# A change to a kernel

A Trainium2 kernel in Tile for eight cores. Each change is traced through the code before it is run; then its result is given, and at the end why.

## The inputs

From the reference program:

~~~python
D_MODEL = 2048
BATCH = 1
SEQ = 512
DEPTH = 1
CTX_LEN = 256
GRID_W = 64
D_MIX = D_MODEL
GLA_HEADS = 4
GLA_DK = 128
GLA_DV = 256
GLA_KW = GLA_HEADS * GLA_DK
GLA_VW = GLA_HEADS * GLA_DV
GATE_RANK = 16
GATE_NORM = 16.0
CHUNK = 64
CONV_W = D_MIX - GLA_VW
CONV_K = 3
FFN_HIDDEN = -(-8 * D_MODEL // (3 * 256)) * 256
IN_COLS = 2 * GLA_KW + 2 * GLA_VW + 2 * GATE_RANK + 3 * CONV_W
EPS = 1e-6
kernel_name = "hymba_style_gla_shortconv_flow_block"
_drawn_inputs = setup_float32
def setup_float32(seed: int = 0) -> dict:
    key = jax.random.key(0)
    ks = jax.random.split(key, 24)
    nrm = lambda k, shape, s: jax.random.normal(k, shape, jnp.float32) * s
    D, L = D_MODEL, DEPTH
    return {
        "x": nrm(ks[0], (BATCH, SEQ, D), 1.0),
        "c": nrm(ks[1], (BATCH, D), 1.0),
        "ctx": nrm(ks[2], (BATCH, CTX_LEN, D), 1.0),
        "c_ctx": nrm(ks[3], (D,), 1.0),
        "w_mod": nrm(ks[4], (L, D, 6 * D), 0.5 * D ** -0.5),
        "b_mod": nrm(ks[5], (L, 6 * D), 0.01),
        "norm1_g": 1.0 + nrm(ks[6], (L, D), 0.05),
        "norm2_g": 1.0 + nrm(ks[7], (L, D), 0.05),
        "w_in": nrm(ks[8], (L, D, IN_COLS), D ** -0.5),
        "w_gate_f": nrm(ks[9], (L, GATE_RANK, GLA_KW), GATE_RANK ** -0.5),
        "b_gate_f": nrm(ks[10], (L, GLA_KW), 0.1),
        "w_gate_b": nrm(ks[11], (L, GATE_RANK, GLA_KW), GATE_RANK ** -0.5),
        "b_gate_b": nrm(ks[12], (L, GLA_KW), 0.1),
        "gla_norm_g": 1.0 + nrm(ks[13], (L, GLA_DV), 0.05),
        "conv_w": nrm(ks[14], (L, CONV_K, CONV_W), CONV_K ** -0.5),
        "w_out": nrm(ks[15], (L, D_MIX, D), D_MIX ** -0.5),
        "w_ffn_gate": nrm(ks[16], (L, D, FFN_HIDDEN), D ** -0.5),
        "w_ffn_up": nrm(ks[17], (L, D, FFN_HIDDEN), D ** -0.5),
        "w_ffn_down": nrm(ks[18], (L, FFN_HIDDEN, D), FFN_HIDDEN ** -0.5),
        "final_g": 1.0 + nrm(ks[19], (D,), 0.05),
    }
def setup_float32(seed=0):
    import zlib
    import numpy as np
    out = dict(_drawn_inputs(seed))
    spreads = {}
    factors = {'ctx': 3.25,
     'c_ctx': 4.959,
     'b_mod': 3.826,
     'norm2_g': 3.762,
     'w_gate_f': 3.641,
     'b_gate_f': 8.0,
     'w_gate_b': 3.18,
     'b_gate_b': 8.0,
     'gla_norm_g': 7.403}
    for name, (base, spread) in spreads.items():
        noise = np.random.default_rng([zlib.crc32(name.encode()), seed]).standard_normal(out[name].shape)
        drawn = base * np.exp(spread * noise) if base else spread * noise
        out[name] = __import__('jax').numpy.asarray(drawn.astype(out[name].dtype))
    for name, factor in factors.items():
        out[name] = (out[name] * factor).astype(out[name].dtype)
    return out
def setup_inputs():
    return {k: jnp.asarray(v).astype(jnp.bfloat16) for k, v in setup_float32(0).items()}
~~~

## The kernel

This version passes the check below. Lines that stand in the diff are not repeated here, as marked.

~~~python
import concourse.bass as bass
from concourse import mybir
AX = ("core_a", "core_b", "hbm")
G = [list(range(8))]
ACT = mybir.ActivationFunctionType
ALU = mybir.AluOpType
BF = mybir.dt.bfloat16
F32 = mybir.dt.float32
D = 2048
EPS = 1e-6
def input_shard_spec():
    return {
        "norm1_g": (None, AX),
        "norm2_g": (None, AX),
        "w_gate_f": (None, None, ("core_a", "core_b")),
        "b_gate_f": (None, ("core_a", "core_b")),
        "w_gate_b": (None, None, ("core_a", "core_b")),
        "b_gate_b": (None, ("core_a", "core_b")),
        "gla_norm_g": (None, "hbm"),
        "conv_w": (None, None, AX),
        "w_out": (None, None, AX),
        "w_ffn_down": (None, None, AX),
        "final_g": (AX,),
    }
def kernel(tc, ins, outs):
    nc = tc.nc
    V, S, T, GP, SP = nc.vector, nc.scalar, nc.tensor, nc.gpsimd, nc.sync
    KB = 1024
    pid = SP.partition_id()
    pidg = GP.partition_id()
    from contextlib import ExitStack
    with ExitStack() as es:
        ar = es.enter_context(tc.sbuf_pool(name="arena", bufs=1))
        ps = es.enter_context(tc.psum_pool(name="psum", bufs=8))
        region = {"M": [172 * KB, 195 * KB], "E": [195 * KB, 208 * KB - 32], "L": [195 * KB, 208 * KB - 32],
                  "C": [24 * KB, 32 * KB + 512], "A": [122 * KB, 148 * KB], "Z": [97 * KB, 100 * KB]}
        placed = {}
        def at(off, shape, dt, name, bufs=None):
            return ar.tile(shape, dt, name=name, tag=name, offset=off, bufs=bufs)
        def sb(shape, dt, name, bufs=1, r="M"):
            if name not in placed:
                n = 1
                for v_ in shape[1:]:
                    n *= v_
                n *= 4 if dt == F32 else 2
                n = (n + 31) // 32 * 32 * bufs
                placed[name] = region[r][0]
                region[r][0] += n
                assert region[r][0] <= region[r][1], (name, r, region)
            return at(placed[name], shape, dt, name, bufs)
        def pt(shape, dt=F32, name="ps"):
            return ps.tile(shape, dt, name=name, tag="ps")
        x_d = ins["x"].rearrange("o (t p) d -> p (o t) d", p=128)
        ctx_d = ins["ctx"].rearrange("o (t p) d -> p (o t) d", p=128)
        wm_d = ins["w_mod"].rearrange("o (k p) (g c) -> p (o k) g c", p=128, g=6)
        wi_d = ins["w_in"].rearrange("o (k p) c -> p (o k) c", p=128)
        wo_d = ins["w_out"].rearrange("o (k p) c -> p (o k) c", p=128)
        wg_d = ins["w_ffn_gate"].rearrange("o (k p) c -> p (o k) c", p=128)
# ... lines 59 to 131 stand in the diff
        GP.affine_select(out=maskf[:], in_=maskf[:], compare_op=ALU.is_ge, fill=0.0, base=0,
                         pattern=[[1, 128]], channel_multiplier=-1)
        GP.memset(maskf[0:64, 64:128], 0.0)
        GP.memset(maskb[:], 1.0)
        GP.affine_select(out=maskb[:], in_=maskb[:], compare_op=ALU.is_ge, fill=0.0, base=0,
                         pattern=[[-1, 128]], channel_multiplier=1)
        GP.memset(maskb[64:128, 0:64], 0.0)
# ... lines 139 to 156 stand in the diff
        V.reciprocal(ce[:], ce[:])
        cs = sb([32, 128], BF, "cs", r="E")
        V.tensor_mul(cs[:], ce[:], crow[:])
        pc = pt([128, 32], BF)
        T.transpose(pc[:], cs[:], ident[0:32, 0:32])
        csT = sb([128, 2, 16], BF, "csT")
        V.tensor_copy(csT[:], pc[:].rearrange("p (w k) -> p w k", w=2))
        pv = pt([128, 22], BF)
        T.transpose(pv[:], vrow[:], ident[0:22, 0:22])
        vec = sb([128, 22], F32, "vec")
        V.tensor_copy(vec[:], pv[:])
        bsc1 = sb([128, 2], F32, "bsc1")
        V.tensor_scalar_add(bsc1[:], vec[:, 2:4], 1.0)
        bsc2 = sb([128, 2], F32, "bsc2")
        V.tensor_scalar_add(bsc2[:], vec[:, 8:10], 1.0)
        nbg = sb([128, 2], F32, "nbg")
        V.tensor_scalar_mul(nbg[:], vec[:, 16:18], -1.0)
        pm = [[pt([128, 2], name="pm") for i in range(2)] for g in range(2)]
        for k in range(16):
            for g in range(2):
                for i in range(2):
                    T.matmul(pm[g][i][:], lhsT=wA[:, k, g, i * 128 : i * 128 + 128], rhs=csT[:, :, k],
                             start=k == 0, stop=k == 15)
# ... lines 180 to 223 stand in the diff
            pl = pt([32, 128], BF)
            T.transpose(pl[:], lg[:], ident[:])
            V.tensor_copy(lT[:, t * 128 : t * 128 + 128], pl[:])
# ... lines 227 to 233 stand in the diff
        for d in range(2):
            base = (100 + 11 * d) * KB
            for nm, off, w in [("zc", 0, 768), ("L", 3, 768), ("cum", 6, 768), ("eq", 9, 512)]:
                gla[d][nm] = at(base + off * KB, [128, w], F32, f"{nm}{d}")
            gla[d]["nla"], gla[d]["dd"], gla[d]["ekd"] = gla[d]["L"], gla[d]["zc"], gla[d]["zc"]
            gla[d]["suf"] = gla[d]["L"]
            gla[d]["ek"] = gla[d]["cum"] if d == 0 else gla[d]["L"]
            gla[d]["dec"] = sb([128, 12], F32, f"dec{d}")
        def gates(seg):
            c0, n = SEG[seg]
            sl = slice(c0, c0 + n)
            ch = n // 64
            for d in range(2):
                g = gla[d]
                p = pt([128, n])
                T.matmul(p[:], lhsT=wgt[:, d, :], rhs=lT[:, sl], start=True, stop=True)
                V.tensor_scalar(g["zc"][:, sl], p[:], nbg[:, d : d + 1], 40.0, ALU.add, ALU.min)
                S.activation(g["zc"][:, sl], g["zc"][:, sl], ACT.Exp)
                S.activation(g["L"][:, sl], g["zc"][:, sl], ACT.Ln, bias=1.0)
                V.scalar_tensor_tensor(g["nla"][:, sl], p[:], nbg[:, d : d + 1], g["L"][:, sl], ALU.add, ALU.max)
                V.tensor_tensor_scan(g["cum"][:, sl], smask[:, 0:n], g["nla"][:, sl], 0.0, ALU.mult, ALU.add)
                cu = g["cum"][:, sl].rearrange("p (c t) -> p c t", t=64)
                dd = g["dd"][:, sl]
                ddc = dd.rearrange("p (c t) -> p c t", t=64)
                last = cu[:, :, 63:64]
                S.activation(g["dec"][:, c0 // 64 : c0 // 64 + ch], last.rearrange("p c o -> p (c o)"), ACT.Exp,
                             scale=-1.0 / 16)
                lastb = last.to_broadcast([128, ch, 64])
                if d == 0:
                    V.tensor_tensor(ddc, cu, lastb, ALU.subtract)
                    S.activation(g["ekd"][:, sl], dd, ACT.Exp, scale=1.0 / 16)
                    src = g["cum"]
                else:
                    GP.tensor_tensor(dd, g["cum"][:, sl], g["nla"][:, sl], ALU.subtract)
                    if seg == 0:
                        V.tensor_tensor(g["suf"][:, 0:512].rearrange("p (c t) -> p c t", t=64), lastb, ddc, ALU.subtract)
                    S.activation(g["ekd"][:, sl], dd, ACT.Exp, scale=-1.0 / 16)
                    src = g["suf"]
                if seg == 0:
                    S.activation(g["eq"][:], src[:, 0:512], ACT.Exp, scale=-1.0 / 16)
                    S.activation(g["ek"][:, 0:512], src[:, 0:512], ACT.Exp, scale=1.0 / 16)
        kT = sb([128, 768], BF, "kT", r="A")
        qT = sb([128, 512], BF, "qT", r="A")
        qe = [sb([128, 512], BF, f"qe{d}", r="A") for d in range(2)]
        ke = [sb([128, 512], BF, f"ke{d}", r="A") for d in range(2)]
        kd = [sb([128, 768], BF, f"kd{d}", r="A") for d in range(2)]
        kdt = [sb([128, 6, 128], BF, f"kdt{d}", r="A") for d in range(2)]
# ... lines 281 to 287 stand in the diff
            S.copy(kT[:, sl], p[:])
            for d in range(2):
# ... lines 290 to 295 stand in the diff
                    T.transpose(pk[:, t, :], kd[d][:, c0 + t * 128 : c0 + t * 128 + 128], ident[:])
                V.tensor_copy(kdt[d][:, c0 // 128 : c0 // 128 + nt, :], pk[:])
                for e in range(2):
                    dp = pt([128, nt, 128])
                    b = e * 64
                    for t in range(nt):
                        dsp[d][c0 // 64 + 2 * t + e] = dp[:, t, :]
                        T.matmul(dp[:, t, :], lhsT=kdt[d][b : b + 64, c0 // 128 + t, :],
                                 rhs=v_sb[b : b + 64, c0 // 128 + t, :], start=True, stop=True)
        state = [None, None]
        seqs = ([8, 9, 10, 11] + list(range(8)), [11, 10, 9, 8] + list(range(7, -1, -1)))
        def recur(steps):
            for n in steps:
                for d in range(2):
                    c = seqs[d][n]
                    st = state[d]
                    if n >= 4:
                        S.copy(sprev[d][:, c, :], st[:])
                    if n == 11:
                        continue
                    new = sb([128, 128], F32, f"st{d}", bufs=3, r="A")
                    if st is None:
                        V.tensor_copy(new[:], dsp[d][c])
# ... lines 319 to 342 stand in the diff
                T.matmul(psc[:, t, :], lhsT=ke[d][:, t * 128 : t * 128 + 128], rhs=qe[d][:, t * 128 : t * 128 + 128],
                         start=True, stop=True)
# ... lines 345 to 357 stand in the diff
            for t in range(4):
                T.matmul(po[:, t * 128 : t * 128 + 128], lhsT=v_sb[:, t, :], rhs=scm[d][:, t, :], start=first,
                         stop=False, skip_group_check=True)
                first = False
        for n in range(8):
            for d in range(2):
                c = n if d == 0 else 7 - n
                T.matmul(po[:, c * 64 : c * 64 + 64], lhsT=sprev[d][:, c, :], rhs=qe[d][:, c * 64 : c * 64 + 64],
# ... lines 366 to 390 stand in the diff
                         yv[:].rearrange("p r w -> p (r w)")[:, h * 256 : h * 256 + 256])
        mo = [at((156 + 4 * h) * KB, [128, 8, 256], BF, f"mo{h}") for h in range(2)]
        mc = [at((164 + 4 * h) * KB, [128, 8, 256], BF, f"mc{h}") for h in range(2)]
        oss8 = sb([8, 512], F32, "oss8")
        def bcast(cc, i, dst, src, pat="R p f -> S p R f"):
            n = cc.remote_dma_broadcast_einops(dst, src, remote_sem=cc.sems[i], repeat=pat)
            cc.wait_inc(cc.sems[i], n, acquire=[dst])
        sh2a = sb([128, 8, 2], F32, "sh2a")
        sh2o = sb([128, 2], F32, "sh2o")
        pr = pt([128, 6])
        for g in range(3):
            for i in range(2):
                for k in range(16):
                    T.matmul(pr[:, g * 2 + i : g * 2 + i + 1], lhsT=wm3[:, k, g, i * 128 : i * 128 + 128],
                             rhs=csT[:, 0, k : k + 1], start=k == 0, stop=k == 15)
        gt1 = sb([128, 2], F32, "gt1")
        V.tensor_add(gt1[:], pr[:, 0:2], vec[:, 4:6])
        V.tensor_add(sh2o[:], pr[:, 2:4], vec[:, 6:8])
        s2 = sb([128, 2], F32, "s2")
        V.tensor_add(s2[:], pr[:, 4:6], bsc2[:])
        V.tensor_mul(s2[:], s2[:], vec[:, 14:16])
        with tc.collective(replica_groups=G, shared_outs=[oss8[:], mo[0][:], mo[1][:], mc[0][:], mc[1][:], sh2a[:]],
                           sems=6) as cc:
            bcast(cc, 0, oss8[:], oss[:], "R p f -> S (R p) f")
            bcast(cc, 1, mo[0][:], og[0][:])
            bcast(cc, 2, mo[1][:], og[1][:])
# ... lines 417 to 442 stand in the diff
            for t in range(4):
                T.transpose(p[:, t * 128 : t * 128 + 128], xown[:, t, i * 128 : i * 128 + 128], ident[:])
            V.tensor_copy(xT[:, i, :], p[:])
        xn = [sb([128, 2, 256], F32, f"xn{h}") for h in range(2)]
        mm = [sb([128, 2, 256], BF, f"mm{h}") for h in range(2)]
        ssr = [sb([1, 256], F32, f"ssr{h}") for h in range(2)]
        ss8 = [sb([8, 256], F32, f"ss8{h}") for h in range(2)]
        mall = [at((68 + 8 * h) * KB, [128, 8, 2, 256], BF, f"mall{h}") for h in range(2)]
        h2 = [at((84 + 8 * h) * KB, [128, 16, 256], BF, f"h2{h}") for h in range(2)]
        h2t = [at((156 + 4 * h) * KB, [128, 16, 128], BF, f"h2t{h}") for h in range(2)]
        def outproj(h):
            hs = slice(h * 256, h * 256 + 256)
            for R in range(8):
                V.tensor_mul(mo[h][:, R, :], mo[h][:, R, :], rb[R // 2][:, hs])
            p1 = pt([1, 256])
# ... lines 458 to 466 stand in the diff
                S.activation(xsq[:], xn[h][:, i, :], ACT.Square)
                T.matmul(p1[:], lhsT=onesb[:, 0:1], rhs=xsq[:], start=i == 0, stop=i == 1)
            S.copy(ssr[h][:], p1[:])
        outproj(0)
        outproj(1)
        with tc.collective(replica_groups=G, shared_outs=[t[:] for t in ss8 + mall], sems=4) as cc:
            for h in range(2):
# ... lines 474 to 481 stand in the diff
        fgb = sb([128, 256], F32, "fgb")
        xtok = at(168 * KB, [128, 4, 256], F32, "xtok")
        def late_small():
            p = pt([128, 256])
            for k in range(16):
                T.matmul(p[:], lhsT=csB[:, k, :], rhs=wgt2[:, k, :], start=k == 0, stop=False)
            T.matmul(p[:], lhsT=onesb[0:1, :], rhs=rows[:, 0, :], start=False, stop=True)
            S.copy(gt2b[:], p[:])
            p = pt([128, 256])
            T.matmul(p[:], lhsT=onesb[0:1, :], rhs=rows[:, 1, :], start=True, stop=True)
            S.copy(fgb[:], p[:])
            for t in range(4):
                p = pt([128, 256])
                for i in range(2):
# ... lines 496 to 506 stand in the diff
                V.tensor_scalar_add(h2[h][:, k, :], h2[h][:, k, :], sh2a[:, R, i : i + 1])
            GP.tensor_copy(h2t[h][:], h2[h][:, :, bass.ds((pidg % 2) * 128, 128)])
        acto = [sb([128, 5, 256], BF, f"acto{h}", r="L") for h in range(2)]
        actt = [sb([128, 128], BF, f"actt{h}", r="L") for h in range(2)]
        acta = [at(22 * h * KB, [128, 8, 5, 256], BF, f"acta{h}") for h in range(2)]
        actx = [at((22 * h + 20) * KB, [128, 8, 128], BF, f"actx{h}") for h in range(2)]
        def glu(o, pg_, pu_, n):
            sg = sb([128, 256], BF, "sg", bufs=3, r="L")
            S.activation(sg[:, 0:n], pg_[:], ACT.Silu)
            V.tensor_mul(o, pu_[:], sg[:, 0:n])
        def ffn_up(h, js):
            pgs = {j: pt([128, 256]) for j in js}
            pus = {j: pt([128, 256]) for j in js}
            for k in range(16):
                for j in js:
                    T.matmul(pgs[j][:], lhsT=wgm[:, k, j * 128 : j * 128 + 128], rhs=h2[h][:, k, :], start=k == 0, stop=k == 15)
                    T.matmul(pus[j][:], lhsT=wum[:, k, j * 128 : j * 128 + 128], rhs=h2[h][:, k, :], start=k == 0, stop=k == 15)
            for j in js:
                glu(acto[h][:, j, :], pgs[j], pus[j], 256)
        def ffn_tail(h):
            pg_, pu_ = pt([128, 128]), pt([128, 128])
            for k in range(16):
# ... lines 529 to 535 stand in the diff
        ffn_up(0, [4])
        ffn_tail(0)
        late_small()
        ffn_up(1, [0])
        ffn_up(1, [1])
        ffn_up(1, [2])
        ffn_up(1, [3])
        ffn_up(1, [4])
        ffn_tail(1)
        with tc.collective(replica_groups=G, shared_outs=[t[:] for t in acta + actx], sems=6) as cc:
            for h in range(2):
                bcast(cc, 3 * h, acta[h][:, :, 0:3, :], acto[h][:, 0:3, :], "R p j f -> S p R j f")
                bcast(cc, 3 * h + 1, acta[h][:, :, 3:5, :], acto[h][:, 3:5, :], "R p j f -> S p R j f")
                bcast(cc, 3 * h + 2, actx[h][:], actt[h][:])
        pay = [sb([128, 129], F32, f"pay{t}", r="L") for t in range(4)]
        yall = [at((100 + 5 * t) * KB, [128, 8, 129], F32, f"yall{t}") for t in range(4)]
        def down(t):
            h, ts = t // 2, slice((t % 2) * 128, (t % 2) * 128 + 128)
            p = pt([128, 256])
            n = 0
            for js in ([0, 1, 2], [3, 4]):
                for R in range(8):
                    for j in js:
                        T.matmul(p[:], lhsT=acta[h][:, R, j, ts], rhs=wd[:, R * 5 + j, :], start=n == 0, stop=False)
                        n += 1
            av = actx[h][:].rearrange("p (j e) t -> p j (e t)", e=2)
            for j in range(4):
                T.matmul(p[:], lhsT=av[:, j, ts], rhs=wd[:, 40 + j, :], start=False, stop=j == 3)
            y = sb([128, 256], F32, "y", bufs=2, r="L")
            V.tensor_mul(y[:], p[:], gt2b[:])
            V.tensor_add(y[:], y[:], xtok[:, t, :])
            V.tensor_mul(pay[t][:, 0:128].bitcast(BF), y[:], fgb[:])
            yj = sb([128, 256], BF, "yj", bufs=2, r="L")
            S.activation(yj[:], y[:], ACT.Square, accum_out=pay[t][:, 128:129])
        for t in range(4):
            down(t)
        with tc.collective(replica_groups=G, shared_outs=[t[:] for t in yall], sems=4) as cc:
            for t in range(4):
                bcast(cc, t, yall[t][:], pay[t][:])
        for t in range(4):
            r = sb([128, 1], F32, "rf", bufs=2)
            ssv = yall[t][:, :, 128:129].rearrange("p r o -> p (r o)")
            V.reduce_sum(r[:], ssv, axis=mybir.AxisListType.X)
            S.activation(r[:], r[:], ACT.Ln, scale=1.0 / D, bias=epsc[:])
            S.activation(r[:], r[:], ACT.Exp, scale=-0.5)
            ot = at((120 + 4 * t) * KB, [128, 8, 256], BF, f"ot{t}")
            V.tensor_scalar_mul(ot[:], yall[t][:].bitcast(BF)[:, :, 0:256], r[:])
            SP.dma_start(out=out_d[:, t, :], in_=ot[:].rearrange("p r c -> p (r c)"))
~~~

## The check

Each version is built for the chip and then run in the instruction-level simulator with its race detector on. The run must end, and the outputs must be finite and agree with the reference within bounds. A version can fail by a data race, a semaphore race, a deadlock, NaN or inf, wrong values, a read of memory that it has not written, or a refusal by the build. The simulator fills memory that was never written with NaN and refuses most reads of bytes that still belong to an earlier tile. Tile gives a tile its slot at its first write; tiles of one tag take their slots in the order in which the code first writes them, while other ready work may be reordered; a deadlock over slots is found when the kernel is built.

## Change 1, to the kernel above

~~~diff
--- before.py
+++ after.py
@@ -59,73 +59,58 @@
         wu_d = ins["w_ffn_up"].rearrange("o (k p) c -> p (o k) c", p=128)
         wd_d = ins["w_ffn_down"].rearrange("o (k p) c -> p (o k) c", p=128)
         out_d = outs[0].rearrange("o (t p) d -> p (o t) d", p=128)
+        hist = []
+        def ld(out, in_, after=None):
+            i = SP.dma_start(out=out, in_=in_)
+            if len(hist) >= 4:
+                tc.add_manual_dep(i.ins, hist[-4].ins.name, mybir.DependencyInfo(
+                    mybir.DependencyClass.Sync, mybir.DependencyReason.DATA), reason="window of loads")
+            if after is not None:
+                tc.add_manual_dep(i.ins, after.ins.name, mybir.DependencyInfo(
+                    mybir.DependencyClass.Sync, mybir.DependencyReason.DATA), reason="exchange first")
+            hist.append(i)
+            return i
+        S.preload_act_table_set("natural_log_exp_and_others")
+        wA = at(24 * KB, [128, 16, 2, 256], BF, "wA")
+        xr = at(40 * KB, [96, D], BF, "xr")
+        def load_wA(k0, k1):
+            for k in range(k0, k1, 4):
+                for g in range(2):
+                    SP.dma_start(out=wA[:, k : k + 4, g, :], in_=wm_d[:, k : k + 4, g, bass.ds(pid * 256, 256)])
+        SP.dma_start(out=xr[0:64, :], in_=ins["x"].rearrange("o t d -> (o t) d")[bass.ds(pid * 64, 64), :])
+        SP.dma_start(out=xr[64:96, :], in_=ins["ctx"].rearrange("o t d -> (o t) d")[bass.ds(pid * 32, 32), :])
+        load_wA(0, 8)
         crow = sb([32, 128], BF, "crow")
         SP.dma_start(out=crow[0:16, :], in_=ins["c"].rearrange("o (k q) -> (o k) q", q=128))
         SP.dma_start(out=crow[16:32, :], in_=ins["c_ctx"].rearrange("(k q) -> k q", q=128))
         vrow = sb([22, 128], BF, "vrow")
-        S.dma_start(out=vrow[12:14, :], in_=ins["norm1_g"].rearrange("o (i q) -> (o i) q", q=128))
-        S.dma_start(out=vrow[14:16, :], in_=ins["norm2_g"].rearrange("o (i q) -> (o i) q", q=128))
-        S.dma_start(out=vrow[16:17, :], in_=ins["b_gate_f"][:, :])
-        S.dma_start(out=vrow[17:18, :], in_=ins["b_gate_b"][:, :])
-        S.dma_start(out=vrow[18:19, :], in_=ins["gla_norm_g"][:, :])
-        S.dma_start(out=vrow[19:22, :], in_=ins["conv_w"].rearrange("o j c -> (o j) c"))
-        wgt = sb([32, 2, 128], BF, "wgt")
-        V.memset(wgt[:], 0.0)
-        S.dma_start(out=wgt[0:16, 0, :], in_=ins["w_gate_f"].rearrange("o r c -> (o r) c"))
-        S.dma_start(out=wgt[16:32, 1, :], in_=ins["w_gate_b"].rearrange("o r c -> (o r) c"))
-        SP.dma_start(
-            out=vrow[0:12, :].rearrange("(g i) q -> g i q", g=6) if False else vrow[0:12, :],
-            in_=ins["b_mod"].rearrange("o (g r i q) -> (o g) r i q", g=6, r=8, i=2)[:, bass.ds(pid, 1)].rearrange(
-                "g r i q -> (g r i) q"
-            )
-            if False
-            else ins["b_mod"].rearrange("o (g c) -> (o g) c", g=6)[:, bass.ds(pid * 256, 256)],
-        )
-        wA = at(24 * KB, [128, 16, 2, 256], BF, "wA")
-        for k in range(0, 16, 4):
-            for g in range(2):
-                SP.dma_start(out=wA[:, k : k + 4, g, :], in_=wm_d[:, k : k + 4, g, bass.ds(pid * 256, 256)])
-        xr = [at(i * 4 * KB, [128, D], BF, f"xr{i}") for i in range(6)]
+        SP.dma_start(out=vrow[0:12, :], in_=ins["b_mod"].rearrange("o (g c) -> (o g) c", g=6)[:, bass.ds(pid * 256, 256)])
+        load_wA(8, 16)
         w_in = {}
         wvg = at(68 * KB, [128, 16, 160], BF, "wvg")
+        hcol = (pid // 2) * 128
         def load_in(name, off, col):
             w_in[name] = at(off, [128, 16, 128], BF, "w_" + name)
-            for k in range(0, 16, 8):
-                SP.dma_start(out=w_in[name][:, k : k + 8, :], in_=wi_d[:, k : k + 8, bass.ds(col, 128)])
-        for t in range(2):
-            SP.dma_start(out=xr[t][:], in_=x_d[:, t, :])
-        SP.dma_start(out=wvg[:, :, 128:160], in_=wi_d[:, :, 3072:3104])
-        for k in range(0, 16, 8):
-            SP.dma_start(out=wvg[:, k : k + 8, 0:128], in_=wi_d[:, k : k + 8, bass.ds(pid * 128 + 1024, 128)])
-        for t in range(2, 4):
-            SP.dma_start(out=xr[t][:], in_=x_d[:, t, :])
-        hcol = (pid // 2) * 128
-        load_in("k", 73 * KB, hcol + 512)
-        for t in range(2):
-            SP.dma_start(out=xr[4 + t][:], in_=ctx_d[:, t, :])
-        load_in("q", 77 * KB, hcol)
-        load_in("g", 81 * KB, pid * 128 + 2048)
-        load_in("cc", 85 * KB, pid * 128 + 4128)
-        load_in("cx", 89 * KB, pid * 128 + 5152)
-        load_in("cb", 93 * KB, pid * 128 + 3104)
-        xown = sb([128, 4, 256], BF, "xown", r="E")
-        SP.dma_start(out=xown[:], in_=x_d[:, :, bass.ds(pid * 256, 256)])
-        rows = sb([1, 2, 256], BF, "rows")
-        SP.dma_start(out=rows[:, 0, :], in_=ins["b_mod"][:, bass.ds(pid * 256 + 5 * D, 256)])
-        SP.dma_start(out=rows[:, 1, :], in_=ins["final_g"].rearrange("(o c) -> o c", o=1))
-        wm3 = at(0, [128, 16, 3, 256], BF, "wm3")
-        for g in range(3):
-            for k in range(0, 16, 8):
-                SP.dma_start(out=wm3[:, k : k + 8, g, :], in_=wm_d[:, k : k + 8, 2 + g, bass.ds(pid * 256, 256)])
-        wout = at(148 * KB, [128, 16, 256], BF, "wout")
-        for k in range(0, 16, 8):
-            SP.dma_start(out=wout[:, k : k + 8, :], in_=wo_d[:, k : k + 8, :])
+            for k in range(0, 16, 4):
+                ld(w_in[name][:, k : k + 4, :], wi_d[:, k : k + 4, bass.ds(col, 128)])
         ident = sb([128, 128], BF, "ident")
         identf = sb([128, 128], F32, "identf")
         GP.memset(identf[:], 0.0)
         GP.affine_select(out=identf[:], in_=identf[:], compare_op=ALU.not_equal, fill=1.0, base=0,
                          pattern=[[-1, 128]], channel_multiplier=1)
         GP.tensor_copy(ident[:], identf[:])
+        epsc = sb([128, 1], F32, "epsc")
+        GP.memset(epsc[:], EPS)
+        GP.dma_start(out=vrow[12:14, :], in_=ins["norm1_g"].rearrange("o (i q) -> (o i) q", q=128))
+        GP.dma_start(out=vrow[14:16, :], in_=ins["norm2_g"].rearrange("o (i q) -> (o i) q", q=128))
+        GP.dma_start(out=vrow[16:17, :], in_=ins["b_gate_f"][:, :])
+        GP.dma_start(out=vrow[17:18, :], in_=ins["b_gate_b"][:, :])
+        GP.dma_start(out=vrow[18:19, :], in_=ins["gla_norm_g"][:, :])
+        GP.dma_start(out=vrow[19:22, :], in_=ins["conv_w"].rearrange("o j c -> (o j) c"))
+        wgt = sb([32, 2, 128], BF, "wgt")
+        V.memset(wgt[:], 0.0)
+        GP.dma_start(out=wgt[0:16, 0, :], in_=ins["w_gate_f"].rearrange("o r c -> (o r) c"))
+        GP.dma_start(out=wgt[16:32, 1, :], in_=ins["w_gate_b"].rearrange("o r c -> (o r) c"))
         maskf = sb([128, 128], F32, "maskf", r="E")
         maskb = sb([128, 128], F32, "maskb", r="E")
         GP.memset(maskf[:], 1.0)
@@ -139,18 +124,42 @@
         smask = sb([128, 512], F32, "smask", r="E")
         GP.memset(smask[:], 1.0)
         GP.memset(smask[:].rearrange("p (c t) -> p c t", t=64)[:, :, 0:1], 0.0)
-        epsc = sb([128, 1], F32, "epsc")
-        GP.memset(epsc[:], EPS)
         onesb = sb([128, 128], BF, "onesb")
         GP.memset(onesb[:], 1.0)
         ones8 = sb([8, 128], F32, "ones8")
         GP.memset(ones8[:], 1.0)
-        selh = sb([8, 4, 128], F32, "selh", r="E")
-        GP.memset(selh[:], 1.0)
-        GP.affine_select(out=selh[:], in_=selh[:], compare_op=ALU.is_ge, fill=0.0, base=0,
-                         pattern=[[-2, 4], [0, 128]], channel_multiplier=1)
-        GP.affine_select(out=selh[:], in_=selh[:], compare_op=ALU.is_ge, fill=0.0, base=1,
-                         pattern=[[2, 4], [0, 128]], channel_multiplier=-1)
+        sel4 = sb([8, 4], F32, "sel4")
+        GP.memset(sel4[:], 1.0)
+        GP.affine_select(out=sel4[:], in_=sel4[:], compare_op=ALU.is_ge, fill=0.0, base=0,
+                         pattern=[[-2, 4]], channel_multiplier=1)
+        GP.affine_select(out=sel4[:], in_=sel4[:], compare_op=ALU.is_ge, fill=0.0, base=1,
+                         pattern=[[2, 4]], channel_multiplier=-1)
+        bsel = sb([4, 4, 128], BF, "bsel", r="E")
+        GP.memset(bsel[:], 1.0)
+        GP.affine_select(out=bsel[:], in_=bsel[:], compare_op=ALU.is_equal, fill=0.0, base=0,
+                         pattern=[[-1, 4], [0, 128]], channel_multiplier=1)
+        hx = at(148 * KB, [128, 8, 16, 64], BF, "hx")
+        hc = at(164 * KB, [128, 8, 16, 32], BF, "hc")
+        ss = sb([96, 2], F32, "ss")
+        junk = at(100 * KB, [96, D], BF, "junk")
+        S.activation(junk[:], xr[:], ACT.Square, accum_out=ss[:, 0:1])
+        S.activation(ss[:, 0:1], ss[:, 0:1], ACT.Ln, scale=1.0 / D, bias=epsc[0:96, :])
+        S.activation(ss[:, 0:1], ss[:, 0:1], ACT.Exp, scale=-0.5)
+        diag = at(107 * KB, [96, 96], BF, "diag")
+        V.tensor_scalar_mul(diag[:], identf[0:96, 0:96], ss[:, 0:1])
+        hm = at(104 * KB, [128, 16, 64], BF, "hm")
+        hmc = at(106 * KB, [128, 16, 32], BF, "hmc")
+        phx = [pt([128, 8, 64]) for _ in range(2)]
+        phc = pt([128, 16, 32])
+        for k in range(16):
+            T.matmul(phx[k // 8][:, k % 8, :], lhsT=xr[0:64, k * 128 : k * 128 + 128], rhs=diag[0:64, 0:64],
+                     start=True, stop=True)
+        V.tensor_copy(hm[:, 0:8, :], phx[0][:])
+        S.copy(hm[:, 8:16, :], phx[1][:])
+        for k in range(16):
+            T.matmul(phc[:, k, :], lhsT=xr[64:96, k * 128 : k * 128 + 128], rhs=diag[64:96, 64:96],
+                     start=True, stop=True)
+        V.tensor_copy(hmc[:], phc[:])
         ce = sb([32, 128], F32, "ce", r="E")
         S.activation(ce[:], crow[:], ACT.Exp, scale=-1.0)
         V.tensor_scalar_add(ce[:], ce[:], 1.0)
@@ -180,44 +189,64 @@
         ab = sb([128, 2, 2, 2], F32, "ab")
         for i in range(2):
             V.tensor_scalar(ab[:, i, 0, :], pm[1][i][:], bsc1[:, i : i + 1], vec[:, 12 + i : 13 + i], ALU.add, ALU.mult)
-            V.tensor_scalar(ab[:, i, 1, :], pm[0][i][:], vec[:, i : i + 1], None, ALU.add)
-        aball = sb([128, 8, 8], F32, "aball")
-        with tc.collective(replica_groups=G, shared_outs=[aball[:]], sems=1) as cc:
-            n = cc.remote_dma_broadcast_einops(aball[:], ab[:].rearrange("p i k w -> p (i k w)"),
-                                               remote_sem=cc.sems[0], repeat="R p f -> S p R f")
-            cc.wait_inc(cc.sems[0], n, acquire=[aball[:]])
+            abl = V.tensor_scalar(ab[:, i, 1, :], pm[0][i][:], vec[:, i : i + 1], None, ALU.add)
+        aball = sb([128, 8, 2, 2, 2], F32, "aball")
+        ld(wvg[:, :, 128:160], wi_d[:, :, 3072:3104])
+        for k in range(0, 16, 4):
+            ld(wvg[:, k : k + 4, 0:128], wi_d[:, k : k + 4, bass.ds(pid * 128 + 1024, 128)], after=abl if k == 8 else None)
+        load_in("k", 73 * KB, hcol + 512)
+        load_in("q", 77 * KB, hcol)
+        load_in("g", 81 * KB, pid * 128 + 2048)
+        load_in("cc", 85 * KB, pid * 128 + 4128)
+        load_in("cx", 89 * KB, pid * 128 + 5152)
+        load_in("cb", 93 * KB, pid * 128 + 3104)
+        xown = sb([128, 4, 256], BF, "xown", r="E")
+        ld(xown[:], x_d[:, :, bass.ds(pid * 256, 256)])
+        rows = sb([1, 2, 256], BF, "rows")
+        ld(rows[:, 0, :], ins["b_mod"][:, bass.ds(pid * 256 + 5 * D, 256)])
+        ld(rows[:, 1, :], ins["final_g"].rearrange("(o c) -> o c", o=1))
+        wm3 = at(0, [128, 16, 3, 256], BF, "wm3")
+        for g in range(3):
+            for k in range(0, 16, 4):
+                ld(wm3[:, k : k + 4, g, :], wm_d[:, k : k + 4, 2 + g, bass.ds(pid * 256, 256)])
+        with tc.collective(replica_groups=G, shared_outs=[hx[:], hc[:], aball[:]], sems=4) as cc:
+            for half in range(2):
+                hsl = slice(half * 8, half * 8 + 8)
+                n = cc.remote_dma_broadcast_einops(hx[:, :, hsl, :], hm[:, hsl, :], remote_sem=cc.sems[half],
+                                                   repeat="R p k t -> S p R k t")
+                cc.wait_inc(cc.sems[half], n, acquire=[hx[:, :, hsl, :]])
+            n = cc.remote_dma_broadcast_einops(aball[:].rearrange("p r i k w -> p r (i k w)"),
+                                               ab[:].rearrange("p i k w -> p (i k w)"),
+                                               remote_sem=cc.sems[2], repeat="R p f -> S p R f")
+            cc.wait_inc(cc.sems[2], n, acquire=[aball[:]])
+            n = cc.remote_dma_broadcast_einops(hc[:], hmc[:], remote_sem=cc.sems[3], repeat="R p k t -> S p R k t")
+            cc.wait_inc(cc.sems[3], n, acquire=[hc[:]])
         hT = at(44 * KB, [128, 16, 768], BF, "hT")
-        junk = at(40 * KB, [128, D], BF, "junk")
-        rs = sb([128, 6], F32, "rs")
-        diag = {}
-        def stats(t):
-            ss = sb([128, 1], F32, "ss", bufs=3)
-            S.activation(junk[:], xr[t][:], ACT.Square, accum_out=ss[:])
-            S.activation(ss[:], ss[:], ACT.Ln, scale=1.0 / D, bias=epsc[:])
-            S.activation(ss[:], ss[:], ACT.Exp, scale=-0.5)
-            diag[t] = sb([128, 128], BF, f"diag{t}", r="A")
-            V.tensor_scalar_mul(diag[t][:], identf[:], ss[:])
-        def make_h(t0, w):
-            for t in (t0, t0 + 1):
-                stats(t)
+        for w, (src, c0, n) in enumerate(((hx, 0, 512), (hc, 512, 256))):
             for k in range(16):
                 R, i = divmod(k, 2)
-                p = pt([128, 256])
-                for j in range(2):
-                    T.matmul(p[:, j * 128 : j * 128 + 128], lhsT=xr[t0 + j][:, k * 128 : k * 128 + 128],
-                             rhs=diag[t0 + j][:], start=True, stop=True)
-                a, b = aball[:, R, i * 4 + w : i * 4 + w + 1], aball[:, R, i * 4 + 2 + w : i * 4 + 3 + w]
-                o = hT[:, k, t0 * 128 : t0 * 128 + 256]
-                if k % 3 == 2:
-                    S.activation(o, p[:], ACT.Identity, scale=a, bias=b)
+                o = hT[:, k, c0 : c0 + n].rearrange("p (r t) -> p r t", r=8)
+                a_, b_ = aball[:, R, i, 0, w : w + 1], aball[:, R, i, 1, w : w + 1]
+                if k % 4 == 3:
+                    S.activation(o, src[:, :, k, :], ACT.Identity, scale=a_, bias=b_)
                 else:
-                    V.tensor_scalar(o, p[:], a, b, ALU.mult, ALU.add)
+                    V.tensor_scalar(o, src[:, :, k, :], a_, b_, ALU.mult, ALU.add)
+        wout = at(148 * KB, [128, 16, 256], BF, "wout")
+        for k in range(0, 16, 4):
+            ld(wout[:, k : k + 4, :], wo_d[:, k : k + 4, :])
+        pw = pt([128, 512])
+        for i in range(10):
+            T.matmul(pw[:], lhsT=ident[:], rhs=hm[:, 0:8, :], start=True, stop=True)
+        def hrhs(c0, n, k):
+            return hT[:, k, c0 : c0 + n]
+        def hstat(t, k):
+            return hT[:, k, t * 128 : t * 128 + 128]
         v_sb = sb([128, 6, 128], BF, "v_sb", r="A")
         lT = sb([32, 768], BF, "lT", r="A")
         def proj_vg(t):
             p = pt([128, 160])
             for k in range(16):
-                T.matmul(p[:], lhsT=hT[:, k, t * 128 : t * 128 + 128], rhs=wvg[:, k, :], start=k == 0, stop=k == 15)
+                T.matmul(p[:], lhsT=hstat(t, k), rhs=wvg[:, k, :], start=k == 0, stop=k == 15)
             S.copy(v_sb[:, t, :], p[:, 0:128])
             lg = sb([128, 32], BF, "lg", bufs=2)
             V.tensor_scalar_mul(lg[:], p[:, 128:160], -1.0)
@@ -227,7 +256,7 @@
         def proj(name, c0, n):
             p = pt([128, n])
             for k in range(16):
-                T.matmul(p[:], lhsT=w_in[name][:, k, :], rhs=hT[:, k, c0 : c0 + n], start=k == 0, stop=k == 15)
+                T.matmul(p[:], lhsT=w_in[name][:, k, :], rhs=hrhs(c0, n, k), start=k == 0, stop=k == 15)
             return p
         SEG = [(0, 512), (512, 256)]
         gla = [dict() for _ in range(2)]
@@ -281,7 +310,7 @@
         sprev = [sb([128, 8, 128], BF, f"sprev{d}", r="A") for d in range(2)]
         scm = [sb([128, 4, 128], BF, f"scm{d}", r="A") for d in range(2)]
         dsp = [[None] * 12 for _ in range(2)]
-        def k_parts(seg):
+        def k_proj(seg):
             c0, n = SEG[seg]
             sl = slice(c0, c0 + n)
             p = proj("k", c0, n)
@@ -290,6 +319,9 @@
                 GP.tensor_mul(kd[d][:, sl], kT[:, sl], gla[d]["ekd"][:, sl])
                 if seg == 0:
                     V.tensor_mul(ke[d][:], kT[:, sl], gla[d]["ek"][:, 0:512])
+        def k_states(seg):
+            c0, n = SEG[seg]
+            for d in range(2):
                 nt = n // 128
                 pk = pt([128, nt, 128], BF)
                 for t in range(nt):
@@ -319,24 +351,24 @@
                     else:
                         V.scalar_tensor_tensor(new[:], st[:], gla[d]["dec"][:, c : c + 1], dsp[d][c], ALU.mult, ALU.add)
                     state[d] = new
-        make_h(0, 0)
-        for t in (0, 1):
-            proj_vg(t)
-        make_h(2, 0)
-        for t in (2, 3):
+        for t in range(4):
             proj_vg(t)
         gates(0)
-        make_h(4, 1)
+        k_proj(0)
         for t in (4, 5):
             proj_vg(t)
         gates(1)
-        k_parts(1)
-        recur(range(0, 4))
-        k_parts(0)
+        k_proj(1)
         pq = proj("q", 0, 512)
         S.mul(qT[:], pq[:], 128 ** -0.5)
         for d in range(2):
             V.tensor_mul(qe[d][:], qT[:], gla[d]["eq"][:])
+        k_states(1)
+        recur(range(0, 4))
+        pg = proj("g", 0, 512)
+        gs = sb([128, 512], F32, "gs", r="C")
+        S.activation(gs[:], pg[:], ACT.Silu)
+        k_states(0)
         for d in range(2):
             psc = pt([128, 4, 128])
             for t in range(4):
@@ -345,13 +377,17 @@
             m = (maskf, maskb)[d]
             V.tensor_tensor(scm[d][:], psc[:], m[:].unsqueeze(1).to_broadcast([128, 4, 128]), ALU.mult)
         recur(range(4, 12))
-        pg = proj("g", 0, 512)
-        ge = sb([128, 512], F32, "ge", r="C")
-        gs = sb([128, 512], F32, "gs", r="C")
-        S.activation(ge[:], pg[:], ACT.Exp, scale=-1.0)
-        V.tensor_scalar_add(ge[:], ge[:], 1.0)
-        V.reciprocal(ge[:], ge[:])
-        V.scalar_tensor_tensor(gs[:], pg[:], vec[:, 18:19], ge[:], ALU.mult, ALU.mult)
+        pcc = proj("cc", 0, 512)
+        ccs = sb([128, 512], F32, "ge", r="C")
+        S.copy(ccs[:], pcc[:])
+        pcx = proj("cx", 0, 512)
+        up = sb([128, 8, 66], F32, "up", r="C")
+        GP.memset(up[:], 0.0)
+        V.tensor_mul(up[:, :, 1:65], pcx[:].rearrange("p (r w) -> p r w", w=64), ccs[:].rearrange("p (r w) -> p r w", w=64))
+        yv = sb([128, 8, 64], F32, "yv", r="C")
+        S.mul(yv[:], up[:, :, 1:65], vec[:, 20:21])
+        V.scalar_tensor_tensor(yv[:], up[:, :, 0:64], vec[:, 19:20], yv[:], ALU.mult, ALU.add)
+        V.scalar_tensor_tensor(yv[:], up[:, :, 2:66], vec[:, 21:22], yv[:], ALU.mult, ALU.add)
         po = pt([128, 512])
         first = True
         for d in range(2):
@@ -366,25 +402,15 @@
                          start=False, stop=n == 7 and d == 1, skip_group_check=True)
         osq = sb([128, 512], BF, "osq", r="E")
         S.activation(osq[:], po[:], ACT.Square)
+        og = [sb([128, 256], BF, f"og{h}", r="E") for h in range(2)]
+        for h in range(2):
+            V.scalar_tensor_tensor(og[h][:], po[:, h * 256 : h * 256 + 256], vec[:, 18:19],
+                                   gs[:, h * 256 : h * 256 + 256], ALU.mult, ALU.mult)
+        pcb = proj("cb", 0, 512)
         pss = pt([1, 512])
         T.matmul(pss[:], lhsT=onesb[:, 0:1], rhs=osq[:], start=True, stop=True)
         oss = sb([1, 512], F32, "oss", r="E")
         S.copy(oss[:], pss[:])
-        og = [sb([128, 256], BF, f"og{h}", r="E") for h in range(2)]
-        for h in range(2):
-            V.tensor_mul(og[h][:], po[:, h * 256 : h * 256 + 256], gs[:, h * 256 : h * 256 + 256])
-        pcc = proj("cc", 0, 512)
-        ccs = sb([128, 512], F32, "ge", r="C")
-        S.copy(ccs[:], pcc[:])
-        pcx = proj("cx", 0, 512)
-        up = sb([128, 8, 66], F32, "up", r="C")
-        GP.memset(up[:], 0.0)
-        V.tensor_mul(up[:, :, 1:65], pcx[:].rearrange("p (r w) -> p r w", w=64), ccs[:].rearrange("p (r w) -> p r w", w=64))
-        yv = sb([128, 8, 64], F32, "yv", r="C")
-        S.mul(yv[:], up[:, :, 1:65], vec[:, 20:21])
-        V.scalar_tensor_tensor(yv[:], up[:, :, 0:64], vec[:, 19:20], yv[:], ALU.mult, ALU.add)
-        V.scalar_tensor_tensor(yv[:], up[:, :, 2:66], vec[:, 21:22], yv[:], ALU.mult, ALU.add)
-        pcb = proj("cb", 0, 512)
         yc = [sb([128, 256], BF, f"yc{h}", r="E") for h in range(2)]
         for h in range(2):
             V.tensor_mul(yc[h][:], pcb[:, h * 256 : h * 256 + 256],
@@ -417,26 +443,31 @@
             bcast(cc, 3, mc[0][:], yc[0][:])
             bcast(cc, 4, mc[1][:], yc[1][:])
             bcast(cc, 5, sh2a[:], sh2o[:])
+        p4 = pt([4, 512])
+        T.matmul(p4[:], lhsT=sel4[:], rhs=oss8[:], start=True, stop=True)
+        r4f = sb([4, 512], F32, "r4f", r="Z")
+        r4 = sb([4, 512], BF, "r4", r="Z")
+        S.activation(r4f[:], p4[:], ACT.Ln, scale=1.0 / 256, bias=epsc[0:4, :])
+        S.activation(r4[:], r4f[:], ACT.Exp, scale=-0.5)
         rb = []
         for h4 in range(4):
             p = pt([128, 512])
-            T.matmul(p[:], lhsT=selh[:, h4, :], rhs=oss8[:], start=True, stop=True)
-            r = at((33 + 2 * h4) * KB, [128, 512], F32, f"rb{h4}")
-            S.activation(r[:], p[:], ACT.Ln, scale=1.0 / 256, bias=epsc[:])
-            S.activation(r[:], r[:], ACT.Exp, scale=-0.5)
-            rb.append(r)
+            T.matmul(p[:], lhsT=bsel[:, h4, :], rhs=r4[:], start=True, stop=True)
+            rb.append(p)
         wgm = at(100 * KB, [128, 16, 640], BF, "wgm")
         wum = at(120 * KB, [128, 16, 640], BF, "wum")
         wgx = at(140 * KB, [128, 16, 128], BF, "wgx")
         wux = at(144 * KB, [128, 16, 128], BF, "wux")
-        for k in range(0, 16, 4):
-            SP.dma_start(out=wgm[:, k : k + 4, :], in_=wg_d[:, k : k + 4, bass.ds(pid * 640, 640)])
-            SP.dma_start(out=wum[:, k : k + 4, :], in_=wu_d[:, k : k + 4, bass.ds(pid * 640, 640)])
+        for c0, c1 in ((0, 384), (384, 640)):
+            for k in range(0, 16, 4):
+                ld(wgm[:, k : k + 4, c0:c1], wg_d[:, k : k + 4, bass.ds(pid * 640 + c0, c1 - c0)])
+                ld(wum[:, k : k + 4, c0:c1], wu_d[:, k : k + 4, bass.ds(pid * 640 + c0, c1 - c0)])
         for k in range(0, 16, 8):
-            SP.dma_start(out=wgx[:, k : k + 8, :], in_=wg_d[:, k : k + 8, bass.ds(hcol + 5120, 128)])
-            SP.dma_start(out=wux[:, k : k + 8, :], in_=wu_d[:, k : k + 8, bass.ds(hcol + 5120, 128)])
+            ld(wgx[:, k : k + 8, :], wg_d[:, k : k + 8, bass.ds(hcol + 5120, 128)])
+            ld(wux[:, k : k + 8, :], wu_d[:, k : k + 8, bass.ds(hcol + 5120, 128)])
         wgt2 = at(24 * KB, [128, 16, 256], BF, "wgt2")
-        SP.dma_start(out=wgt2[:], in_=wm_d[:, :, 5, bass.ds(pid * 256, 256)])
+        for k in range(0, 16, 8):
+            ld(wgt2[:, k : k + 8, :], wm_d[:, k : k + 8, 5, bass.ds(pid * 256, 256)])
         xT = at(66 * KB, [128, 2, 512], BF, "xT")
         for i in range(2):
             p = pt([128, 512], BF)
@@ -458,9 +489,9 @@
             for i in range(2):
                 p = pt([128, 256])
                 for R in range(8):
-                    T.matmul(p[:], lhsT=wout[:, 8 + R, i * 128 : i * 128 + 128], rhs=mc[h][:, R, :], start=R == 0, stop=False)
+                    T.matmul(p[:], lhsT=wout[:, R, i * 128 : i * 128 + 128], rhs=mo[h][:, R, :], start=R == 0, stop=False)
                 for R in range(8):
-                    T.matmul(p[:], lhsT=wout[:, R, i * 128 : i * 128 + 128], rhs=mo[h][:, R, :], start=False, stop=R == 7)
+                    T.matmul(p[:], lhsT=wout[:, 8 + R, i * 128 : i * 128 + 128], rhs=mc[h][:, R, :], start=False, stop=R == 7)
                 V.scalar_tensor_tensor(xn[h][:, i, :], p[:], gt1[:, i : i + 1], xT[:, i, hs], ALU.mult, ALU.add)
                 S.mul(mm[h][:, i, :], xn[h][:, i, :], s2[:, i : i + 1])
                 xsq = sb([128, 256], BF, "xsq", bufs=2)
@@ -474,8 +505,8 @@
                 bcast(cc, 2 * h, ss8[h][:], ssr[h][:], "R p f -> S (R p) f")
                 bcast(cc, 2 * h + 1, mall[h][:], mm[h][:], "R p i f -> S p R i f")
         wd = at(44 * KB, [128, 44, 256], BF, "wd")
-        for k in range(0, 44, 11):
-            SP.dma_start(out=wd[:, k : k + 11, :], in_=wd_d[:, k : k + 11, :])
+        for k in range(0, 44, 4):
+            ld(wd[:, k : k + 4, :], wd_d[:, k : k + 4, :])
         csB = at(164 * KB, [128, 16, 128], BF, "csB")
         V.tensor_copy(csB[:], csT[:, 0, :].unsqueeze(2).to_broadcast([128, 16, 128]))
         gt2b = sb([128, 256], F32, "gt2b")
@@ -496,11 +527,12 @@
                     T.transpose(p[:, i * 128 : i * 128 + 128], xn[t // 2][:, i, (t % 2) * 128 : (t % 2) * 128 + 128], identf[:])
                 S.copy(xtok[:, t, :], p[:])
         r2 = [sb([128, 256], F32, f"r2{h}") for h in range(2)]
-        def make_h2(h):
+        def make_r2(h):
             p = pt([128, 256])
             T.matmul(p[:], lhsT=ones8[:], rhs=ss8[h][:], start=True, stop=True)
             S.activation(r2[h][:], p[:], ACT.Ln, scale=1.0 / D, bias=epsc[:])
             S.activation(r2[h][:], r2[h][:], ACT.Exp, scale=-0.5)
+        def make_h2(h):
             for k in range(16):
                 R, i = divmod(k, 2)
                 V.tensor_mul(h2[h][:, k, :], mall[h][:, R, i, :], r2[h][:])
@@ -529,7 +561,9 @@
                 T.matmul(pg_[:], lhsT=wgx[:, k, :], rhs=h2t[h][:, k, :], start=k == 0, stop=k == 15)
                 T.matmul(pu_[:], lhsT=wux[:, k, :], rhs=h2t[h][:, k, :], start=k == 0, stop=k == 15)
             glu(actt[h][:], pg_, pu_, 128)
+        make_r2(0)
         make_h2(0)
+        make_r2(1)
         ffn_up(0, [0, 1, 2])
         make_h2(1)
         ffn_up(0, [3])
~~~

### Trace

1. The hunks in order.
 - Loads: `ld` with a four-deep window; `xr` becomes one 96-row tile at 40 KB; `wA` is loaded in two parts; small loads move from S to GP.
 - Constants: `sel4` (M) and `bsel` (E) replace `selh`.
 - Front end: each core normalises 64 x rows and 32 ctx rows into `hm`/`hmc` (PSUM `phx`, `phc`). A four-semaphore collective fills `hx`, `hc`, `aball`; `hT` is built from these; `pw` is a matmul with no reader.
 - Middle: `k_parts` splits into `k_proj`/`k_states`; the q and g projections and the convolution move; `gs` uses Silu, and `vec[:, 18:19]` moves into `og`.
 - After the head exchange: `p4`, `r4f`, `r4` (region Z), and `rb` stays in PSUM; loads of `wgm`, `wum`, `wgt2`, `wd` are recut; the `outproj` halves swap; `make_r2` is split off.

2. Rows and indices. Core r loads `bass.ds(pid * 64, 64)`, 8·64 = 512, and `bass.ds(pid * 32, 32)`, 8·32 = 256. Writes to `xr[0:64]` and `xr[64:96]` cover all 96 partitions that `S.activation(junk[:], xr[:], ...)` reads. `ss` column 1 is never written; every use is `ss[:, 0:1]`. `epsc` is set by GP ahead of its use in code order, and the bias slice `epsc[0:96, :]` matches 96 rows.

3. `phx[k // 8][:, k % 8, :]`: k=0 goes to tile 0 column 0, k=8 to tile 1 column 0, k=15 to tile 1 block 7. Each tile is 8·64·4 = 2048 bytes, one bank; `phc` is 16·32·4 = 2048. The product is xrᵀ·diag, giving [128, 64] and [128, 32]. Does repeated `start=True` in one bank damage earlier blocks? The Trainium skill's PSUM page says that the flag clears bits and not data; each block is a finished group, so the data stay. Do K=64 at row 0 and K=32 at row 64 collide in a bank? The row tiles write different PSUM tiles, `phx` and `phc`. Operands start together at partition 64, a legal row group. Closed by the separate tiles.

4. `hT`. `hx[:, :, k, :]` is [128, 8, 64], and the output view has r=8, t=64, so column r·64+t is token r·64+t, the former order. For ctx, n=256 gives t=32. At k=0, R=0, i=0; at k=7, R=3, i=1; at k=15, R=7, i=1, meeting core R's 256 columns. `ab[:, i, 0, :]` is the scale (from `pm[1]`, `bsc1`) and `ab[:, i, 1, :]` the shift; `aball[:, R, i, 0, w]` and `[.., 1, w]` read them so. Same values, with one extra bf16 rounding in `hm`.

5. Semaphores. `sems=4`; indices 0 and 1 (halves), 2 (`aball`), 3 (`hc`). Each has one broadcast and one `wait_inc` of its own n, so no wait can be met by another transfer. Halves 0:8 and 8:16 of the k axis are disjoint, and all of `hx`, `hc`, `aball` is acquired before `hT` reads it.

6. Space by address. `wA` 24–40 KB, `xr` 40–44, `hT` 44–68, `wvg` 68–73, six weights 73–97, `junk` 100–104, `hm` 104–106, `hmc` 106–107, `diag` from 107, `hx` 148–164, `hc` 164–172, `wm3` 0–24. `gla` then reuses 100–122, `wout` 148–156, `mo` 156–164, `mc` 164–172. Could `hm` be overwritten by `L0` (103–106 KB) while still being sent or read by `pw`? Both accesses precede `gates(0)` in the code, and the tile release depends on all accessors. `wout` is first written after the last `hx` read, in code order. No later owner precedes an earlier owner's last use.

7. Regions. Z: `r4f` 2048 + `r4` 1024 = 3072, exactly 97–100 KB; the assert uses `<=`. No other printed tile uses Z. E: 512+512+2048+1024 (`bsel`)+512+256+2048+1024+2048+1024+1024 = 12032, below 13280. C: 2048 (`gs`) + 2048 (`ge`) + 2112 + 2048 = 8256, below 8704. M gains 32 for `sel4`, and the `ss`/`rs` change frees more. A loses the diagonals. Fits.

8. Does the `ld` chain make a cycle? Each load depends on the load four places back, always earlier in code. The one extra edge, `wvg` at k=8 on `abl`, needs `pm`, which needs `wA`, `crow`, `vrow`; those use plain `dma_start`, not `ld`, and come earlier. `wout` waits on `hx`, hence on the other cores' sends, and no core's send needs `wout`. Later loads behind `wout` serve later stages. The chain is acyclic. The direction of `add_manual_dep(i.ins, hist[-4].ins.name, ...)`, with the new instruction first and the prerequisite by name, is a consistent reading; the reverse would make every edge point backwards in code.

9. Coverage of recut loads. `wd`: k = 0, 4, ..., 40, four each, 44 in all. `wgm`: columns 0:384 and 384:640 at k = 0, 4, 8, 12. `wm3`, `wout`: four pieces of four. `wgt2`: two of eight. `wvg`: 128:160 and 0:128. Nothing is unwritten. `vrow` rows 0–11 come from SP and 12–21 from GP, all 22 written; the `wgt` memset precedes its DMAs.

10. PSUM slots, eight in all. `k_states(1)`: four `dp` tiles live plus a `pk`; `recur(range(0, 4))` consumes chunks 8–11 for both directions and frees them. `pg` is consumed by Silu at once. `k_states(0)`: four `dp` (each 4·128·4 = 2048) plus `pk`; then `psc` makes five or six; `recur(4, 12)` frees the rest. `pw` has no reader, but its release follows its last writer. `pm` takes four, after `phx` and `phc` are drained by copies that do not need `pm`.

11. `rb` in PSUM: four banks held until `outproj(1)` multiplies. On top come the `xT` tile, then `p1` and up to two `p`: at most seven or eight. Every waiting tile except `p1` has a reader that needs no later slot; `p1` waits for the second `p`, for which a bank is left among the eight. Is the operand legal? `V.tensor_mul(mo, mo, rb[...])` has one PSUM input on VectorE, which the skill's PSUM page allows, and writes SBUF.

12. Values of `rb`. `sel4` keeps p−2h ≥ 0 and 1+2h−p ≥ 0: h=0 keeps cores 0, 1; h=3 keeps 6, 7. `p4` is [4, 512], Ln with 1/256 and `epsc[0:4, :]`, then Exp at −0.5. `bsel` keeps p = h, so `rb[h]` broadcasts row h of `r4`; bf16 rounding costs about 0.4 percent at most. `rb[R // 2]` still picks the head.

13. Moved gate pieces. `gates(1)` writes columns 512:768, while `k_proj(0)` reads 0:512; `dec` is split by c0//64, 0:8 and 8:12. `qe`, `ke` exist before `psc`; `gs` before `og`; `ccs`, `up`, `yv` before `yc`. `kd` for segment 1 is made before `k_states(1)`. silu(pg)·gn·po equals the former product. `outproj` starts with `mo` R=0 and stops with `mc` R=7, and each half uses its own `wout` rows (R and 8+R).

14. `make_r2(1)` ahead of `ffn_up(0, [0, 1, 2])`: one transient bank, read by Ln before release; the six banks of `ffn_up` then fit. `r2[1]` is written before `make_h2(1)`.

15. Forecast. No fault was met. The riskiest new access is the remote read of `hm` against `L0` over the same bytes; code order with the release on all accessors closes it. The remaining doubt lies in builder calls (`preload_act_table_set`, the Sync manual edge) and in the added bf16 roundings. The version is expected to pass.

Verdict before the run: it passes the check (chance of passing: 80 in 100).

### Result

The version passed the check.

## Why change 1 passed

A near version deadlocked:

~~~text
concourse.bass_interp.DeadlockException: Deadlock detected!
Tile hx_164 (needed by I-366, InstRemoteDMABroadcastHostgenTriggerAnt from kernel.py::215) is waiting for a slot of tag 'hx' (without tag= or offset=, a tile's tag is its name) of pool 'arena' (bufs=1); live tiles on the bytes of that tag's free slots: wout_348.
If tiles on the same bytes must be live at the same time, give one of them other bytes, for example with offset= or a larger ring window.
Core 0, ins I-368, InstRemoteDMABroadcastHostgenTriggerAnt from kernel.py::218 deadlocked waiting for instruction I-366, InstRemoteDMABroadcastHostgenTriggerAnt from kernel.py::215 to complete in instruction I-368
[cut]
~~~

From that version to this one:

~~~diff
--- before.py
+++ after.py
@@ -207,10 +207,7 @@
         ld(rows[:, 1, :], ins["final_g"].rearrange("(o c) -> o c", o=1))
         wm3 = at(0, [128, 16, 3, 256], BF, "wm3")
-        wout = at(148 * KB, [128, 16, 256], BF, "wout")
         for g in range(3):
             for k in range(0, 16, 4):
                 ld(wm3[:, k : k + 4, g, :], wm_d[:, k : k + 4, 2 + g, bass.ds(pid * 256, 256)])
-        for k in range(0, 16, 4):
-            ld(wout[:, k : k + 4, :], wo_d[:, k : k + 4, :])
         with tc.collective(replica_groups=G, shared_outs=[hx[:], hc[:], aball[:]], sems=4) as cc:
             for half in range(2):
@@ -235,4 +232,7 @@
                 else:
                     V.tensor_scalar(o, src[:, :, k, :], a_, b_, ALU.mult, ALU.add)
+        wout = at(148 * KB, [128, 16, 256], BF, "wout")
+        for k in range(0, 16, 4):
+            ld(wout[:, k : k + 4, :], wo_d[:, k : k + 4, :])
         pw = pt([128, 512])
         for i in range(10):
~~~

The easiest place to break was the order of first writes on the bytes from 148 KB. `hx = at(148 * KB, [128, 8, 16, 64], BF, "hx")` takes 16 KiB, 148 to 164 KB, and `wout = at(148 * KB, [128, 16, 256], BF, "wout")` takes 8 KiB, 148 to 156 KB, in the same pool.

The rule comes from the check's text: a tile gets its slot at its first write. The near version's message shows that a tile live on those bytes blocks that slot whatever its tag. There the `ld(wout[...])` calls precede the collective, so `wout` took the bytes first. The message names `hx_164`, needed by I-366, and gives `wout_348` as the live tile. `wout` is released only after its last reader, the matmuls in `outproj`. Those need `hT`, which is built from `hx`, so `wout` cannot be released until `hx` is written, and `hx` cannot be written until `wout` is released. I-368 waiting for I-366 follows from that.

In this version the `at` call and loads of `wout` stand after the `hT` loop, whose `V.tensor_scalar(o, src[:, :, k, :], a_, b_, ALU.mult, ALU.add)` and `S.activation` are the last reads of `hx`. `hx` is written first, read out and released, then `wout` takes the bytes. The load chain adds no cycle, because no send before that point depends on the `wout` loads.

On a chip. No chip run of this version is shown, and a pass in the simulator leaves that open.

The trace in hindsight. The forecast was right. Step 6 decided it: "`wout` is first written after the last `hx` read, in code order" is the order that the near version breaks; step 8 adds that "no core's send needs `wout`", which is too wide: `mm` and `ssr`, sent after `outproj`, are computed from `wout`. What holds is that no send up to the filling of `hx` needs it. Step 15 calls the remote read of `hm` against `L0` the riskiest access, which is not the place the near run shows breaking.

Step 11's "at most seven or eight" is loose but not false: four `rb`, one `p1` and two `p` are seven, and an `xT` tile still live makes eight. Step 7's E sum recounts to 12032. Its "No other printed tile uses Z" is false for the bytes: `h2[1]`, at 92 to 100 KB, covers 97 to 100 KB; it is harmless because `make_h2(1)` comes after the last read of `r4` in the code.

The pass settles step 15's doubts about `preload_act_table_set` and the manual edges for the build, and about the added bf16 roundings for this input. Step 8's direction of `add_manual_dep` was a reading of its arguments.

To carry over. When a tile placed by `offset=` shares bytes with another, check that its first write, prefetch loads included, comes in the code after the other tile's first write, and that the other tile's release does not depend on this one.
